# A change to a kernel

A Trainium2 kernel in Tile. Each change is traced through the code before it is run; then its result is given, and at the end why.

## The inputs

From the reference program:

~~~python
D_MODEL = 1024
BATCH = 1
SEQ = 1024
DEPTH = 1
MIX_WIDTH = D_MODEL
MLA_WIDTH = MIX_WIDTH // 2
RET_WIDTH = MIX_WIDTH - MLA_WIDTH
MLA_HEADS = 4
MLA_NOPE_DIM = 128
MLA_ROPE_DIM = 64
MLA_QK_DIM = MLA_NOPE_DIM + MLA_ROPE_DIM
MLA_V_DIM = MLA_WIDTH // MLA_HEADS
MLA_Q_RANK = 256
MLA_KV_RANK = 128
Q_BLOCK = 128
RET_HEADS = 4
RET_HEAD_DIM = RET_WIDTH // RET_HEADS
RET_CHUNK = 128
MEM_TOKENS = 256
CROSS_HEADS = 4
CROSS_HEAD_DIM = D_MODEL // CROSS_HEADS
N_GROUPS = 4
EXPERTS_PER_GROUP = 8
N_EXPERTS = N_GROUPS * EXPERTS_PER_GROUP
TOP_K = 2
EXPERT_FF = 256
ROPE_BASE = 10000.0
EPS = 1e-6
NEG_INF = -1e30
IN_SPLITS = (MLA_Q_RANK, MLA_KV_RANK, MLA_ROPE_DIM, RET_WIDTH, RET_WIDTH, RET_WIDTH, RET_WIDTH)
IN_COLS = sum(IN_SPLITS)
kernel_name = 'hybrid_mla_retention_hmoe_block'
~~~

The reference program's inputs, by name, type and shape:

~~~text
x: float32 [1, 1024, 1024]
mem: float32 [1, 256, 1024]
positions: int32 [1, 1024]
attn_norm_g: float32 [1, 1024]
w_in: float32 [1, 1024, 2496]
mla_q_norm_g: float32 [1, 256]
mla_w_uq: float32 [1, 256, 768]
mla_kv_norm_g: float32 [1, 128]
mla_w_ukv: float32 [1, 128, 1024]
mla_q_qk_g: float32 [1, 192]
mla_k_qk_g: float32 [1, 192]
ret_gn_g: float32 [1, 512]
w_out: float32 [1, 1024, 1024]
cross_norm_g: float32 [1, 1024]
mem_norm_g: float32 [1, 1024]
cross_w_q: float32 [1, 1024, 1024]
cross_w_kv: float32 [1, 1024, 2048]
cross_q_qk_g: float32 [1, 256]
cross_k_qk_g: float32 [1, 256]
cross_w_o: float32 [1, 1024, 1024]
moe_norm_g: float32 [1, 1024]
router_w_group: float32 [1, 1024, 4]
router_b_group: float32 [1, 4]
router_w_expert: float32 [1, 1024, 32]
router_b_expert: float32 [1, 32]
expert_w_gate: float32 [1, 32, 1024, 256]
expert_w_up: float32 [1, 32, 1024, 256]
expert_w_down: float32 [1, 32, 256, 1024]
~~~

## The kernel

This version passes the check below. Parts that the changes do not touch are left out, as marked.

~~~python
import math
from contextlib import ExitStack
import numpy as np
import concourse.bass as bass
import concourse.tile as tile
from concourse import mybir
from concourse._compat import with_exitstack
import concourse._compat as _compat
def _quiet(msg, *args, **kwargs):
    pass
_compat.warn_once_per_call_stack = _quiet
_compat.log.warn_once_per_call_stack = _quiet
# ... lines 13 to 21 left out
OP = mybir.AluOpType
# ... lines 23 to 25 left out
S = 1024
D = 1024
NT = 8
# ... lines 29 to 39 stand in the diff
C1 = 6.28125
C2 = float(np.float32(int((TWO_PI - C1) * 2 ** 22) / 2 ** 22))
C3 = float(np.float32(TWO_PI - C1 - C2))
MAGIC = 1.5 * 2 ** 23
PI_IN = 3.1415925
def shape_constants():
    lg = np.log(1.0 - 2.0 ** (-5.0 - np.arange(NH)))
# ... lines 47 to 51 left out
    c["ident"] = np.eye(128, dtype=np.float32)
    j = np.arange(128)
    c["tri"] = (j[:, None] <= j[None, :]).astype(np.float32)
    c["neg"] = np.where(j[None, :] <= j[:, None], 0.0, -1e30).astype(np.float32)
    c["dec"] = np.stack([dn, up], 1).astype(np.float32).reshape(NT, 128, 2 * NH).transpose(1, 0, 2).copy()
# ... lines 57 to 67 left out
class Layer:
    def __init__(self, tc, a, out, dbg=None, stop=None):
        self.tc, self.nc, self.a, self.out, self.dbg, self.stop = tc, tc.nc, a, out, dbg or {}, stop
    def slot(self, shape, dtype=F32, name="t", bufs=2):
        return self.P.tile(shape, dtype, name=name, tag=name, bufs=bufs)
    def small(self, shape, name, dtype=F32, bufs=2):
        return self.sm.tile(shape, dtype, name=name, tag=name, bufs=bufs)
    def bank(self, role, n=512):
        t = self.ps.tile([128, 512], F32, name="ps_" + role, tag=role, bufs=self.banks[role])
        return t[:, :n]
    def psum(self, **banks):
        assert sum(banks.values()) <= 8
        self.banks = banks
        return self.tc.tile_pool(name="ps_" + "_".join(banks), bufs=1, space=PSUM, reuse_waits="tile")
# ... lines 82 to 86 left out
    def split(self, H, L, src, scale=None):
        nc = self.nc
        if scale is None:
            nc.scalar.activation(H, src, AF.Copy)
            nc.vector.tensor_tensor(L, src, H.bitcast(F32), OP.subtract)
        else:
            nc.scalar.activation(H, src, AF.Copy, scale=scale)
            nc.vector.scalar_tensor_tensor(L, src, scale, H.bitcast(F32), OP.mult, OP.subtract)
    def transposes(self, dst, src, n):
        for i in range(n):
            self.nc.tensor.transpose(dst[:, i * 128:(i + 1) * 128], src[:, i * 128:(i + 1) * 128], self.ident)
    def rsqrt(self, out, v):
        sh = list(v.shape)
        e = self.mhalf[:, :1].to_broadcast(sh) if len(sh) == 2 else self.mhalf[:, :1, None].to_broadcast(sh)
# ... lines 101 to 108 stand in the diff
                dst = dst.rearrange("p (g c) -> p g c", g=s.shape[1])
            self.nc.sync.dma_start(dst, s)
        if gains is None:
            self.split(H[:, :len(srcs), :n], L[:, :len(srcs), :n], raw[:, :len(srcs), :n])
        else:
            for i in range(len(srcs)):
                self.split(H[:, i, :n], L[:, i, :n], raw[:, i, :n], gains[i])
        return [(H[:, i, :n], L[:, i, :n]) for i in range(len(srcs))]
    def wchunk(self, w, n, gain, nk=8):
        r = []
        for k in range(0, nk, 2):
            ks = [k, k + 1] if k + 1 < nk else [k]
            r += self.wpiece([w(i) for i in ks], n, None if gain is None else [gain[:, i:i + 1] for i in ks], "w")
        return r
    def project(self, out, xt, w):
        n = len(w)
        for k in range(n):
            self.mm3(out, xt[k][0], xt[k][1], w[k][0], w[k][1], k == 0, k == n - 1)
    def dump(self, name, ap):
        if name in self.dbg:
            self.nc.sync.dma_start(self.dbg[name], ap)
    def constants(self):
        nc, a, sm = self.nc, self.a, self.sm
        self.ident = sm.tile([128, 128], F32, name="ident", bufs=1)
        nc.sync.dma_start(self.ident, a["c_ident"])
# ... lines 134 to 136 left out
        nc.gpsimd.tensor_tensor(warm, self.mhalf, self.mhalf, OP.mult)
        nc.gpsimd.tensor_tensor(warm, warm, self.mhalf, OP.pow)
        self.gain = {}
# ... lines 140 to 146 stand in the diff
        self.negb = sm.tile([128, 128], BF, name="negb", bufs=1)
        nc.vector.tensor_copy(self.negb, negf)
        self.identb = sm.tile([128, 128], BF, name="identb", bufs=1)
        nc.vector.tensor_copy(self.identb, self.ident)
        self.dec = sm.tile([128, NT, 2, NH], F32, name="dec", bufs=1)
        nc.sync.dma_start(self.dec.rearrange("p t s h -> p t (s h)"), a["c_dec"])
        for g, n in (("mla_q_norm_g", 2), ("mla_kv_norm_g", 1), ("cross_norm_g", 8), ("mem_norm_g", 8)):
            self.load_gain(g, n)
        self.pos_tables()
    def load_gain(self, name, n):
        t = self.sm.tile([128, n], F32, name=name, bufs=1)
        self.nc.sync.dma_start(t, self.a[name][0].rearrange("(k p) -> p k", p=128))
        self.gain[name] = t
    def pos_tables(self):
        nc, a, sm = self.nc, self.a, self.sm
        pi = sm.tile([128, NT], I32, name="posi", bufs=1)
# ... lines 163 to 182 stand in the diff
            nc.vector.scalar_tensor_tensor(fl(red), fl(n), -C3, fl(red), OP.mult, OP.add)
            nc.vector.tensor_scalar(red, red, sh, PI_IN, OP.add, OP.min)
            nc.vector.tensor_scalar(red, red, -PI_IN, None, OP.max)
            nc.scalar.activation(dst, red, AF.Sin)
# ... lines 187 to 190 left out
    def mla_tables(self):
        nc, sm = self.nc, self.sm
        self.rt = {}
        gg = []
        for name in ("mla_q_qk_g", "mla_k_qk_g"):
            g = self.a[name][0]
            gb = self.small([128, 64], "gb")
            nc.sync.dma_start(gb, g[128:192].partition_broadcast(128))
            gn = self.small([128, 1], "gn")
            nc.sync.dma_start(gn, g[0:128][:, None])
            gg.append(gn)
            C = self.tab.tile([128, NT, 2, 32], F32, name="C" + name, bufs=1)
# ... lines 203 to 210 left out
    def split_T(self, src, m, name, bufs):
        H = self.slot([128, 512], F32R, name + "H", bufs)
        L = self.slot([128, 512], F32R, name + "L", bufs)
        self.split(H[:, :m * 128], L[:, :m * 128], src)
        return [(H[:, i * 128:(i + 1) * 128], L[:, i * 128:(i + 1) * 128]) for i in range(m)]
    def to_T(self, src, nblk, name, bufs, role="tr"):
        xt = []
        for b in range(0, nblk, 4):
            m = min(4, nblk - b)
            tr = self.bank(role)
            self.transposes(tr, src[:, b * 128:(b + m) * 128], m)
            xt += self.split_T(tr[:, :m * 128], m, name, bufs)
        return xt
    def to_T1(self, src, m, name, bufs, vector=False, role="tr"):
        tr = self.bank(role)
        self.transposes(tr, src, m)
        t = self.slot([128, 512], F32, name, bufs)
        if vector:
            self.nc.vector.tensor_copy(t[:, :m * 128], tr[:, :m * 128])
        else:
            self.nc.scalar.activation(t[:, :m * 128], tr[:, :m * 128], AF.Copy)
        return [t[:, i * 128:(i + 1) * 128] for i in range(m)]
    def square(self, acc, src, scale=1.0):
        n = 1
        for k in src.shape[1:]:
            n *= k
        junk = self.sm.tile([128, 512], BF, name="junk", tag="junk", bufs=1)
        j = junk[:, :n]
        self.nc.scalar.activation(j, src, AF.Square, accum_out=acc, scale=scale)
    def inv_rms(self, out, ss, n, tag):
        v = self.small(list(ss.shape), "v_" + tag)
# ... lines 242 to 248 stand in the diff
        self.ss1 = sm.tile([128, NT], F32, name="ss1", bufs=1)
        self.ssx = sm.tile([128, NT, 2], F32, name="ssx", bufs=1)
# ... lines 251 to 253 left out
        wc = None
        for tb in range(NT):
            xt = self.wtile("xin")
            nc.sync.dma_start(xt, x[tb * 128:(tb + 1) * 128, :])
            for i in range(2):
                self.square(self.ssx[:, tb, i:i + 1], xt[:, i * 512:(i + 1) * 512])
            self.xT.append(self.to_T(xt, 8, "xT", 2 * NT))
            if tb == 0:
                wc = self.wchunk(lambda k: w_in[k * 128:(k + 1) * 128, 0:448], 448, self.gain["attn_norm_g"])
            if tb in (1, 3, 7):
                t0 = {1: 0, 3: 2, 7: 4}[tb]
                nc.vector.tensor_tensor(self.ss1[:, t0:tb + 1], self.ssx[:, t0:tb + 1, 0], self.ssx[:, t0:tb + 1, 1],
                                        OP.add)
# ... lines 267 to 269 left out
        for tb in range(NT):
# ... lines 271 to 279 left out
    def phase_b(self):
        nc, a, sm = self.nc, self.a, self.sm
        w_in = a["w_in"][0]
        r2 = sm.tile([128, NT], F32, name="r2", bufs=1)
        nc.vector.tensor_tensor(r2, self.r1, self.r1, OP.mult)
        vs = sm.tile([128, NT, NH], F32, name="vs", bufs=1)
        nc.vector.tensor_tensor(vs, self.dec[:, :, 0, :], r2[:, :, None].to_broadcast([128, NT, NH]), OP.mult)
        os = sm.tile([128, NT, NH], F32, name="os", bufs=1)
        nc.vector.tensor_tensor(os, self.dec[:, :, 1, :], self.r1[:, :, None].to_broadcast([128, NT, NH]), OP.mult)
        rh = sm.tile([128, NT], F32, name="rh", bufs=1)
        nc.vector.tensor_scalar(rh, self.r1, 0.5, None, OP.mult)
        for h in range(NH):
            wc = self.wchunk(lambda k: w_in[k * 128:(k + 1) * 128, 448:2496].rearrange(
                "p (g c) -> p g c", g=4)[:, :, h * 128:(h + 1) * 128], 512, self.gain["attn_norm_g"])
            state = self.bank("st")
            mv = self.small([128, NT, 2], "mv")
            sg = [self.slot([128, 4, 128], name="sg", bufs=4) for _ in range(2)]
            mixr = [self.slot([128, 4, 128], name="mixr", bufs=4) for _ in range(2)]
            ssb = None
# ... lines 299 to 305 stand in the diff
                w2 = self.slot([128, 512], name="w2", bufs=3)
                v = w2[:, 256:384]
                nc.scalar.activation(v, p[:, 256:384], AF.Copy, scale=vs[:, tb, h:h + 1])
                y = p[:, :256].rearrange("p (q s c) -> p q s c", q=2, s=2)
                t1 = wk[:, :256].rearrange("p (q s c) -> p q s c", q=2, s=2)
                nc.vector.tensor_tensor(t1, y, self.cos[:, tb, None, None, :].to_broadcast([128, 2, 2, 64]), OP.mult)
                qk = wk[:, 256:].rearrange("p (q s c) -> p q s c", q=2, s=2)
# ... lines 313 to 315 left out
                qkf = wk[:, 256:]
                nc.vector.tensor_tensor(qkf, qkf, wk[:, :256], OP.add)
                tr = self.bank("tr")
                self.transposes(tr, qkf, 2)
                qkT = w2[:, :256]
                nc.scalar.activation(qkT, tr[:, :256], AF.Copy)
                sc = self.bank("sc")
                nc.tensor.matmul(sc[:, :128], qkT[:, 128:], qkT[:, :128], start=True, stop=True)
                sT = w2[:, 384:]
                nc.vector.tensor_tensor(sT, sc[:, :128], self.tri, OP.mult)
                o = sc[:, 128:256]
                if tb:
                    nc.tensor.matmul(o, qkT[:, :128], ssb, start=True, stop=False)
                nc.tensor.matmul(o, sT, v, start=not tb, stop=True)
# ... lines 330 to 336 stand in the diff
                bn = self.small([128, 6], "bn")
                nc.vector.bn_stats(bn, on)
                nc.vector.bn_aggr(mv[:, tb], bn)
            ve = self.small([128, NT], "ve")
            nc.vector.tensor_scalar(ve, mv[:, :, 1], EPS, None, OP.add)
            rs = self.small([128, NT], "rs")
            self.rsqrt(rs, ve)
            nc.vector.tensor_tensor(rs, rs, rh, OP.mult)
            for tb in range(NT):
                on = mixr[tb // 4][:, tb % 4]
                nc.vector.tensor_scalar(on, on, mv[:, tb, 0:1], rs[:, tb:tb + 1], OP.subtract, OP.mult)
                nc.vector.tensor_tensor(on, on, sg[tb // 4][:, tb % 4], OP.mult)
                if tb % 4 == 3:
                    rows = slice((tb - 3) * 128, (tb + 1) * 128)
                    for dst in [self.mrd] + ([self.dbg["mixr"]] if "mixr" in self.dbg else []):
                        nc.sync.dma_start(dst[rows, h * 128:(h + 1) * 128].rearrange("(t p) c -> p t c", p=128),
                                          mixr[tb // 4])
    def rope_mla(self, out, y, tb, name, heads):
        nc = self.nc
        C, Sn = self.rt[name]
# ... lines 357 to 362 left out
    def phase_c(self):
        nc, a, sm = self.nc, self.a, self.sm
# ... lines 365 to 374 left out
        V = []
        def prepare(tb):
# ... lines 377 to 396 left out
            for i in range(2):
                p = self.bank("pj", 384)
                self.project(p, cT[:2], wuq[i])
                p = p.rearrange("p (h c) -> p h c", h=2)
                for h in range(2):
                    self.square(st[:, 2 * i + h:2 * i + h + 1], p[:, h])
                q = self.slot([128, 3, 128], name="qn")
                nc.scalar.activation(q[:, :2], p[:, :, :128], AF.Copy)
                self.rope_mla(q[:, 2].rearrange("p (h s c) -> p h s c", h=2, s=2),
                              p[:, :, 128:].rearrange("p h (s c) -> p h s c", s=2), tb, "mla_q_qk_g", 2)
                tr = self.bank("trp")
                self.transposes(tr, q.rearrange("p k c -> p (k c)"), 3)
                H = self.slot([128, 3, 128], F32R, name="qTH", bufs=4)
                L = self.slot([128, 3, 128], F32R, name="qTL", bufs=4)
                self.split(H, L, tr[:, :384].rearrange("p (k c) -> p k c", k=3))
                qT.append((H, L))
            f = self.small([128, 8], "f8")
            self.inv_rms(f, st, 192, "f8")
            fq = self.small([128, 4], "fq")
# ... lines 416 to 422 stand in the diff
            nc.vector.tensor_tensor(kr, kr1.rearrange("p h s c -> p h (s c)").to_broadcast([128, NH, 64]),
                                    f[:, 4:8, None].to_broadcast([128, NH, 64]), OP.mult)
            tr = self.bank("trp")
            self.transposes(tr, kn.rearrange("p k c -> p (k c)"), 4)
            self.split(KN[0][:, :, tk], KN[1][:, :, tk], tr.rearrange("p (k c) -> p k c", k=4), self.ggn)
            tr = self.bank("trp")
# ... lines 429 to 431 left out
        def attend(tb, qT, fq):
            tk = slice(tb * 128, (tb + 1) * 128)
# ... lines 434 to 436 left out
            po = self.bank("po")
            for h in range(NH):
                i, hh = divmod(h, 2)
                qH, qL = qT[i]
                rows = slice(64 * hh, 64 * hh + 64)
                mx = self.small([128, 4], "mx")
                sc = []
                for g, (k0, k1) in enumerate(groups):
                    s = self.bank("sc")
                    sn = s[:, :k1 - k0]
                    self.mm3(sn, qH[:, hh], qL[:, hh], KN[0][:, h, k0:k1], KN[1][:, h, k0:k1], True, False)
                    self.mm3(sn, qH[rows, 2], qL[rows, 2], KR[0][rows, i, k0:k1], KR[1][rows, i, k0:k1], False,
                             g < ng - 1)
                    if g == ng - 1:
                        nc.tensor.matmul(s[:, k1 - k0 - 128:k1 - k0], self.identb, self.negb, start=False, stop=True)
                    nc.vector.tensor_reduce(mx[:, g:g + 1], sn, axis=AX.X, op=OP.max)
                    sc.append((sn, k0, k1))
                if ng == 2:
                    nc.vector.tensor_tensor(mx[:, 0:1], mx[:, 0:1], mx[:, 1:2], OP.max)
                nb = self.small([128, 1], "nb")
                nc.vector.scalar_tensor_tensor(nb, mx[:, 0:1], -1.0, fq[:, h:h + 1], OP.mult, OP.mult)
# ... lines 458 to 464 stand in the diff
                if ng == 2:
                    nc.vector.tensor_tensor(su[:, 0:1], su[:, 0:1], su[:, 1:2], OP.add)
                rc = self.small([128, 1], "rc")
                nc.vector.reciprocal(rc, su[:, 0:1])
                PT = []
# ... lines 470 to 476 stand in the diff
            oa = self.slot([128, NH, 128], name="oa")
# ... lines 478 to 522 stand in the diff
        self.inv_rms(self.rx1, t, D, "rx1")
    def phase_e0(self):
        nc, a, sm = self.nc, self.a, self.sm
        gg = []
        for name in ("cross_q_qk_g", "cross_k_qk_g"):
            g = self.small([128, 2], "g_" + name, bufs=1)
# ... lines 529 to 533 left out
        for m in range(2):
            mt = self.wtile("mem")
            nc.sync.dma_start(mt, a["mem"][0][m * 128:(m + 1) * 128, :])
            sq = self.small([128, 4], "sqm")
            for i in range(2):
                self.square(sq[:, i:i + 1], mt[:, i * 512:(i + 1) * 512])
            nc.vector.tensor_tensor(sq[:, 2:3], sq[:, 0:1], sq[:, 1:2], OP.add)
# ... lines 541 to 546 left out
        for c in range(4):
            wc = self.wchunk(lambda k: w[k * 128:(k + 1) * 128, c * 512:(c + 1) * 512], 512, self.gain["mem_norm_g"])
            for m in range(2):
                p = self.bank("pj")
                self.project(p, mT[m], wc)
                if c >= 2:
                    v = self.slot([128, 512], F32, "cVn", 4)
                    nc.scalar.activation(v, p, AF.Copy)
                    self.cV[m][c - 2] = v
                    continue
                ph = p.rearrange("p (h c) -> p h c", h=2)
                st = self.small([128, 2], "stk")
                for h in range(2):
                    self.square(st[:, h:h + 1], ph[:, h])
                f = self.small([128, 2], "fk")
                self.inv_rms(f, st, 256, "fk")
                kn = self.slot([128, 2, 256], name="ckn")
                nc.vector.tensor_tensor(kn, ph, f[:, :, None].to_broadcast([128, 2, 256]), OP.mult)
                tr = self.bank("tr")
                self.transposes(tr, kn.rearrange("p h c -> p (h c)"), 4)
                for i in range(4):
                    h, d = 2 * c + i // 2, i % 2
                    ms = slice(m * 128, (m + 1) * 128)
                    self.split(self.cK[h][0][:, d, ms], self.cK[h][1][:, d, ms], tr[:, i * 128:(i + 1) * 128],
                               ggc[:, d:d + 1])
# ... lines 572 to 583 stand in the diff
                for h in range(2):
                    self.square(st[:, h:h + 1], q[:, h * 256:(h + 1) * 256])
                f = self.small([128, 2], "fcq")
                self.inv_rms(f, st, 256, "fcq")
                nc.vector.tensor_scalar(f, f, 1.0 / 16, None, OP.mult)
                qT = self.to_T(q, 4, "qT", 2)
                s = self.bank("sc")
# ... lines 591 to 595 left out
                mx = self.small([128, 2], "cmx")
                nc.vector.tensor_reduce(mx, s.rearrange("p (h c) -> p h c", h=2), axis=AX.X, op=OP.max)
                nb = self.small([128, 2], "cnb")
                nc.vector.scalar_tensor_tensor(nb, mx, -1.0, f, OP.mult, OP.mult)
                su = self.small([128, 2], "csu")
                P = self.slot([128, 512], name="cP")
# ... lines 602 to 605 left out
                rc = self.small([128, 2], "crc")
                nc.vector.reciprocal(rc, su)
                for h in range(2):
                    hs = slice(h * 256, (h + 1) * 256)
                    nc.vector.tensor_scalar(P[:, hs], P[:, hs], rc[:, h:h + 1], None, OP.mult)
                PT = self.to_T1(P, 4, "PT", 2, True, "trb")
                po = self.bank("po")
                for i in range(4):
                    h, d = divmod(i, 2)
                    vs = slice(h * 256 + d * 128, h * 256 + d * 128 + 128)
                    for m in range(2):
                        nc.tensor.matmul(po[:, i * 128:(i + 1) * 128], self.cV[m][c][:, vs], PT[2 * h + m],
                                         start=(m == 0), stop=(m == 1))
                oc = self.slot([128, 512], name="oc")
                nc.scalar.activation(oc, po, AF.Copy)
                for dst in [self.ocd] + ([self.dbg["oc"]] if "oc" in self.dbg else []):
                    nc.sync.dma_start(dst[c * 512:(c + 1) * 512, tb * 128:(tb + 1) * 128].rearrange(
# ... lines 623 to 683 stand in the diff
        t = lambda n, name: M.tile([128, NT, n], F32, name=name, tag="g_" + name, bufs=1)
        bc = lambda ap, n: ap[:, None, :].to_broadcast([128, NT, n])
        col = lambda ap, n: ap.to_broadcast([128, NT, n])
        V = nc.vector
# ... lines 688 to 694 left out
        slot = M.tile([128, 129], F32, name="slot", bufs=1)
        nc.sync.dma_start(slot, a["c_slot"])
        lg = self.logits
        gl, el = lg[:, :, :4], lg[:, :, 4:]
        one = t(1, "one")
        def first_max(oh, z, n, pk, work):
            V.tensor_reduce(one[:, :, 0], z, axis=AX.X, op=OP.max)
# ... lines 702 to 719 left out
        V.tensor_reduce(es, w32, axis=AX.X, op=OP.add)
        V.tensor_tensor(w32, bias[:, 4:].rearrange("p (g e) -> p e g", g=4)[:, None].to_broadcast([128, NT, 8, 4]), ohb,
                        OP.mult)
        V.tensor_reduce(z, w32, axis=AX.X, op=OP.add)
# ... lines 724 to 738 left out
        for i in range(2):
            V.tensor_tensor(w8, es, oh[i], OP.mult)
            V.tensor_reduce(pw[i][:, :, 0], w8, axis=AX.X, op=OP.add)
        V.tensor_tensor(one, pw[0], pw[1], OP.add)
# ... lines 743 to 752 left out
            V.tensor_tensor(B[i][:, :, 1], B[i][:, :, 2], col(pw[i], NE), OP.mult)
        self.dump("B0", B[0].rearrange("p t s e -> p (t s e)"))
# ... lines 755 to 762 stand in the diff
        nc.tensor.matmul(pr, trib, ind.rearrange("p t e -> p (t e)"), start=True, stop=False)
        for t0 in range(NT - 1):
            nc.tensor.matmul(pr[:, (t0 + 1) * NE:], ones, ind[:, t0:t0 + 1].to_broadcast([128, NT - 1 - t0, NE]),
                             start=False, stop=(t0 == NT - 2))
        pc = self.bank("tr")
# ... lines 768 to 770 left out
        V.tensor_reduce(cnt, pc[:, :NE], axis=AX.X, op=OP.max)
        nch = M.tile([128, 1], I32, name="nch", bufs=1)
        V.tensor_scalar(cnt, cnt, float(CAP - 1), 1.0 / CAP, OP.add, OP.mult)
        V.tensor_scalar(nch, cnt, -0.5 + 0.5 / CAP, None, OP.add)
        self.nch = nch
        wr = t(NE, "wr")
        place = [M.tile([128, NT], F32, name="place%d" % i, bufs=1) for i in range(2)]
        for i in range(2):
            V.tensor_tensor(wr, pr.rearrange("p (t e) -> p t e", t=NT), B[i][:, :, 2], OP.mult)
# ... lines 780 to 787 left out
    def lists(self):
        nc, M = self.nc, self.M
        pl = self.bank("py", 3 * NE)
# ... lines 791 to 803 left out
    def overflow(self):
        tc, nc, a, M = self.tc, self.nc, self.a, self.M
        wg, wu, wd = a["expert_w_gate"][0], a["expert_w_up"][0], a["expert_w_down"][0]
        n = nc.values_load(self.nch[0:1, 0:1], min_val=1, max_val=NCHUNK)
        with tc.For_i(1, n):
# ... lines 809 to 813 left out
            with tc.For_i(0, NE) as e:
# ... lines 815 to 822 left out
                raw = [M.tile([128, 8 * FF], F32, name="raw", tag="raw", bufs=RAWB) for _ in range(3)]
# ... lines 824 to 850 left out
    def expert_act(self, p, gate):
        nc, M = self.nc, self.M
# ... lines 853 to 855 left out
        pj = lambda ap: ap.rearrange("t (p j) -> t j p", j=2)
        nc.vector.scalar_tensor_tensor(act, pj(sl), gate, pj(p[:, FF:]), OP.mult, OP.mult)
        return act.rearrange("t j p -> t (j p)")
    def moe(self):
        nc, a, M = self.nc, self.a, self.M
# ... lines 861 to 868 left out
        for e in range(NE):
# ... lines 870 to 873 left out
            raw = [M.tile([128, 8 * FF], F32, name="raw", tag="raw", bufs=RAWB) for _ in range(3)]
# ... lines 875 to 877 left out
            W = []
            for j in range(4):
                H = M.tile([128, 2, 2, FF], F32R, name="H", tag="H", bufs=HB)
                L = M.tile([128, 2, 2, FF], F32R, name="L", tag="L", bufs=HB)
# ... lines 882 to 886 left out
            for j in range(2):
                H = M.tile([128, D], F32R, name="H", tag="H", bufs=HB)
                L = M.tile([128, D], F32R, name="L", tag="L", bufs=HB)
# ... lines 890 to 892 left out
            for b in range(2):
                tr = self.bank("tr")
                self.transposes(tr, xg[:, b * 512:(b + 1) * 512], 4)
                H = M.tile([128, 512], F32R, name="xH", tag="xH", bufs=4)
                L = M.tile([128, 512], F32R, name="xL", tag="xL", bufs=4)
# ... lines 898 to 908 left out
            for i in range(2):
# ... lines 910 to 913 left out
                nc.scalar.activation(y[:, cs], py, AF.Copy)
            nc.gpsimd.indirect_dma_start(out=self.out, out_offset=bass.IndirectOffsetOnAxis(ap=self.idx[:CAP, e:e + 1],
                                                                                         axis=0),
                                         in_=y[:CAP], in_offset=None, compute_op=OP.add)
    def run(self):
        tc = self.tc
        with ExitStack() as es:
            E = es.enter_context
            self.sm = E(tc.tile_pool(name="sm", bufs=1))
            dr = E(tc.tile_pool(name="dr", bufs=1, space=DRAM))
            self.x1d = dr.tile([S, D], F32, name="x1d")
            self.hmd = dr.tile([S, D], F32, name="hmd")
            self.cd = dr.tile([S, 448], F32, name="cd")
            self.mrd = dr.tile([S, 512], F32, name="mrd")
            self.mad = dr.tile([512, S], F32, name="mad")
            self.ocd = dr.tile([D, S], F32, name="ocd")
# ... lines 930 to 935 stand in the diff
                        self.constants()
                        self.phase_a()
# ... lines 938 to 958 stand in the diff
            with pool("M") as self.M, self.psum(ab=2, py=3, tr=3) as self.ps:
                self.route()
# ... lines 961 to 965 left out
_INS = ['x', 'mem', 'positions', 'attn_norm_g', 'w_in', 'mla_q_norm_g', 'mla_w_uq', 'mla_kv_norm_g', 'mla_w_ukv',
        'mla_q_qk_g', 'mla_k_qk_g', 'ret_gn_g', 'w_out', 'cross_norm_g', 'mem_norm_g', 'cross_w_q', 'cross_w_kv',
# ... lines 968 to 985 left out
~~~

## The check

Each version is built for the chip and then run in the instruction-level simulator with its race detector on. The run must end, and the outputs must be finite and agree with the reference within bounds. A version can fail by a data race, a semaphore race, a deadlock, NaN or inf, wrong values, a read of memory that it has not written, or a refusal by the build. The simulator fills memory that was never written with NaN and refuses most reads of bytes that still belong to an earlier tile. Tile gives a tile its slot at its first write; tiles of one tag take their slots in the order in which the code first writes them, while other ready work may be reordered; a deadlock over slots is found when the kernel is built. The race detector takes semaphore waits and drains, with what follows from them, as order. Queue order serves between TensorE's matmuls and transposes, except in the row-tile case below; on another engine it does not order a compute instruction's write after an earlier compute instruction's read, whatever the distance. It also counts as data races, when nothing orders them, two engines on one PSUM bank and 32-partition quadrant, reads included; two matmuls from different row tiles of one tiling mode into one bank and quadrant; and two Pool instructions in which different Q7 cores both read or both write the same 16 partitions, the cores being counted from each operand's start partition. A wait on an engine's compute instruction covers its earlier compute instructions. Most reads of SBUF or PSUM bytes last written under another tensor's name are refused, padding included.

## Change 1, to the kernel above

~~~diff
--- before.py
+++ after.py
@@ -29,11 +29,13 @@
 EPS = 1e-6
 NE = 32
 FF = 256
-CAP = 128
+CAP = 96
 OUT_ROWS = S + 128
 NCHUNK = -(-S // CAP)
 NH = 4
-WB = 4
+WB = 7
+RB = 2
+PB = 3
 RAWB = 8
 HB = 8
 TWO_PI = 2.0 * math.pi
@@ -101,8 +103,8 @@
         self.nc.gpsimd.tensor_tensor(out, v, e, OP.pow)
     def wpiece(self, srcs, n, gains, name):
         raw = self.wtile().rearrange("p (k n) -> p k n", k=2)
-        H = self.W.tile([128, 2, 512], F32R, name="wh", tag="wh", bufs=WB)
-        L = self.W.tile([128, 2, 512], F32R, name="wl", tag="wl", bufs=WB)
+        H = self.W.tile([128, 2, 512], F32R, name="wh", tag="wh", bufs=self.wb)
+        L = self.W.tile([128, 2, 512], F32R, name="wl", tag="wl", bufs=self.wb)
         for i, s in enumerate(srcs):
             dst = raw[:, i, :n]
             if len(s.shape) == 3:
@@ -140,7 +142,7 @@
         self.load_gain("attn_norm_g", 8)
     def late_constants(self):
         nc, a, sm = self.nc, self.a, self.sm
-        self.tri = sm.tile([128, 128], F32, name="tri", bufs=1)
+        self.tri = self.slot([128, 128], F32, "tri", 1)
         nc.sync.dma_start(self.tri, a["c_tri"])
         negf = self.slot([128, 128], name="negf", bufs=1)
         nc.sync.dma_start(negf, a["c_neg"])
@@ -163,20 +165,20 @@
         nc.sync.dma_start(pi, a["positions"][0].rearrange("(t p) -> p t", p=128))
         pf = sm.tile([128, NT], F32, name="posf", bufs=1)
         nc.vector.tensor_copy(pf, pi)
-        fr = sm.tile([128, 64], F32, name="freq", bufs=1)
+        fr = self.slot([128, 64], F32, "freq", 1)
         nc.sync.dma_start(fr, a["c_freq"])
-        ang = self.slot([128, NT, 64], name="ang", bufs=1)
+        ang = self.slot([128, NT, 64], name="wk", bufs=3)
         for t in range(NT):
             nc.vector.tensor_scalar(ang[:, t], fr, pf[:, t:t + 1], None, OP.mult)
         self.cos = self.slot([128, NT, 64], name="cos", bufs=1)
         sn = self.slot([128, NT, 64], name="sn", bufs=1)
         for dst, sh in ((self.cos, math.pi / 2), (sn, 0.0)):
-            n = self.slot([128, NT, 64], name="n", bufs=1)
+            n = self.slot([128, NT, 64], name="wk", bufs=3)
             nc.vector.tensor_scalar(n, ang, 1.0 / TWO_PI, MAGIC + sh / TWO_PI if sh == 0.0 else 0.25, OP.mult, OP.add)
             if sh:
                 nc.vector.tensor_scalar(n, n, MAGIC, None, OP.add)
             nc.vector.tensor_scalar(n, n, MAGIC, None, OP.subtract)
-            red = self.slot([128, NT, 64], name="red", bufs=1)
+            red = self.slot([128, NT, 64], name="wk", bufs=3)
             fl = lambda x: x.rearrange("p t c -> p (t c)")
             nc.vector.scalar_tensor_tensor(fl(red), fl(n), -C1, fl(ang), OP.mult, OP.add)
             nc.vector.scalar_tensor_tensor(fl(red), fl(n), -C2, fl(red), OP.mult, OP.add)
@@ -242,7 +244,7 @@
         self.nc.vector.tensor_scalar(v, ss, 1.0 / n, EPS, OP.mult, OP.add)
         self.rsqrt(out, v)
     def wtile(self, name="raw"):
-        return self.W.tile([128, 1024], F32, name=name, tag="raw", bufs=3)
+        return self.W.tile([128, 1024], F32, name=name, tag="raw", bufs=self.rb)
     def phase_a(self):
         nc, a, sm = self.nc, self.a, self.sm
         x = a["x"][0]
@@ -299,7 +301,7 @@
             for tb in range(NT):
                 p = self.bank("pj")
                 self.project(p, self.xT[tb], wc)
-                tg = self.small([128, 128], "tg")
+                tg = self.slot([128, 128], name="tg")
                 nc.scalar.activation(tg, p[:, 384:512], AF.Tanh, scale=rh[:, tb:tb + 1])
                 nc.vector.scalar_tensor_tensor(sg[tb // 4][:, tb % 4], tg, 1.0, p[:, 384:512], OP.add, OP.mult)
                 wk = self.slot([128, 512], name="wk", bufs=3)
@@ -330,7 +332,7 @@
                 if tb < NT - 1:
                     nc.tensor.matmul(state[:, :128], qkf[:, 128:], v, start=(tb == 0), stop=(tb == NT - 2),
                                      skip_group_check=True)
-                    ssb = self.small([128, 128], "ssb")
+                    ssb = self.slot([128, 128], name="ssb")
                     nc.scalar.activation(ssb, state[:, :128], AF.Copy)
                 on = mixr[tb // 4][:, tb % 4]
                 nc.scalar.activation(on, o, AF.Copy, scale=os[:, tb, h:h + 1])
@@ -416,7 +418,7 @@
             nc.vector.tensor_scalar(fq, f[:, :4], 192 ** -0.5, None, OP.mult)
             for h in range(NH):
                 nc.vector.tensor_scalar(kn[:, h], kn[:, h], f[:, 4 + h:5 + h], None, OP.mult)
-            krt = self.slot([128, 512], name="krt")
+            krt = self.slot([128, 320], name="krt")
             kr1 = krt[:, 256:320].rearrange("p (h s c) -> p h s c", h=1, s=2)
             self.rope_mla(kr1, c[:, None, 384:448].rearrange("p h (s c) -> p h s c", s=2), tb, "mla_k_qk_g", 1)
             kr = krt[:, :256].rearrange("p (h c) -> p h c", h=NH)
@@ -458,7 +460,7 @@
                 su = self.small([128, 2], "su")
                 P = []
                 for g, (sn, k0, k1) in enumerate(sc):
-                    pt = self.slot([128, 512], name="P", bufs=6)
+                    pt = self.slot([128, 512], name="P", bufs=PB)
                     nc.scalar.activation(pt[:, :k1 - k0], sn, AF.Exp, bias=nb, scale=fq[:, h:h + 1],
                                          accum_out=su[:, g:g + 1])
                     P.append(pt)
@@ -470,7 +472,7 @@
                 for g, (sn, k0, k1) in enumerate(sc):
                     n = k1 - k0
                     nc.vector.tensor_scalar(P[g][:, :n], P[g][:, :n], rc, None, OP.mult)
-                    PT += self.to_T1(P[g], n // 128, "PT", 6)
+                    PT += self.to_T1(P[g], n // 128, "PT", PB)
                 for kb in range(nk):
                     nc.tensor.matmul(po[:, h * 128:(h + 1) * 128], V[kb][:, h], PT[kb], start=(kb == 0),
                                      stop=(kb == nk - 1))
@@ -478,45 +480,58 @@
             nc.scalar.activation(oa, po.rearrange("p (h c) -> p h c", h=NH), AF.Copy)
             for dst in [self.mad] + ([self.dbg["mixa"]] if "mixa" in self.dbg else []):
                 nc.sync.dma_start(dst.rearrange("(h v) t -> v h t", h=NH)[:, :, tk], oa)
+        self.sx1 = sm.tile([128, NT, 2], F32, name="sx1", bufs=1)
+        wr = self.out_weights(4)
         pre = [prepare(0)]
         for tb in range(NT):
             if tb + 1 < NT:
                 pre.append(prepare(tb + 1))
             attend(tb, *pre[tb])
-    def phase_d(self):
-        nc, a, sm = self.nc, self.a, self.sm
-        x = a["x"][0]
-        go = sm.tile([128, 8], F32, name="go", bufs=1)
-        nc.vector.memset(go[:, :4], 1.0)
-        nc.sync.dma_start(go[:, 4:8], a["ret_gn_g"][0].rearrange("(k p) -> p k", p=128))
-        self.sx1 = sm.tile([128, NT, 2], F32, name="sx1", bufs=1)
-        w = a["w_out"][0]
-        oT = [None] * NT
-        self.x1T = [[] for _ in range(NT)]
+            if tb < 4:
+                for t in (2 * tb, 2 * tb + 1):
+                    self.out_part(t, wr, self.mrd, "fl")
+            else:
+                if tb == 4:
+                    wa = self.out_weights(0)
+                for t in ((0,), (1, 2), (3, 4), (5,))[tb - 4]:
+                    self.out_part(t, wa, None, "fl")
+        self.wa = wa
+    def out_weights(self, k0):
+        nc, sm = self.nc, self.sm
+        g = None
+        if k0:
+            g = sm.tile([128, 4], F32, name="go", bufs=1)
+            nc.sync.dma_start(g, self.a["ret_gn_g"][0].rearrange("(k p) -> p k", p=128))
+        w = self.a["w_out"][0]
+        return [self.wchunk(lambda k: w[(k0 + k) * 128:(k0 + k + 1) * 128, c * 512:(c + 1) * 512], 512, g, 4)
+                for c in range(2)]
+    def out_part(self, tb, w, ret, role):
+        nc = self.nc
+        rows = slice(tb * 128, (tb + 1) * 128)
+        m = self.slot([128, 512], name="mr", bufs=2)
+        if ret is not None:
+            nc.sync.dma_start(m, ret[rows, :])
+            oT = self.to_T(m, 4, "oT", 1, role)
+        else:
+            nc.sync.dma_start(m.rearrange("v (h t) -> v h t", h=NH),
+                              self.mad.rearrange("(h v) t -> v h t", h=NH)[:, :, rows])
+            oT = self.split_T(m, 4, "oT", 1)
         for c in range(2):
             cols = slice(c * 512, (c + 1) * 512)
-            wc = self.wchunk(lambda k: w[k * 128:(k + 1) * 128, cols], 512, go)
-            for tb in range(NT):
-                rows = slice(tb * 128, (tb + 1) * 128)
-                if c == 0:
-                    ma = self.slot([128, NH, 128], name="ma")
-                    nc.sync.dma_start(ma, self.mad.rearrange("(h v) t -> v h t", h=NH)[:, :, rows])
-                    mr = self.slot([128, 512], name="mr")
-                    nc.sync.dma_start(mr, self.mrd[rows, :])
-                    oT[tb] = self.split_T(ma.rearrange("p h c -> p (h c)"), 4, "oT", 2 * NT)
-                    oT[tb] += self.to_T(mr, 4, "oT", 2 * NT)
-                xr = self.slot([128, 512], name="xr", bufs=4)
-                nc.sync.dma_start(xr, x[rows, cols])
-                p = self.bank("pj")
-                self.project(p, oT[tb], wc)
-                nc.vector.tensor_tensor(xr, p, xr, OP.add)
-                nc.sync.dma_start(self.x1d[rows, cols], xr)
+            xr = self.slot([128, 512], name="xr", bufs=2)
+            nc.sync.dma_start(xr, self.a["x"][0][rows, cols] if ret is not None else self.x1d[rows, cols])
+            p = self.bank(role)
+            self.project(p, oT, w[c])
+            nc.vector.tensor_tensor(xr, p, xr, OP.add)
+            nc.sync.dma_start(self.x1d[rows, cols], xr)
+            if ret is None:
                 self.square(self.sx1[:, tb, c:c + 1], xr)
-                P, self.P = self.P, self.X
-                self.x1T[tb] += self.to_T(xr, 4, "x1T", 2 * NT)
-                self.P = P
                 if "x1" in self.dbg:
                     nc.sync.dma_start(self.dbg["x1"][rows, cols], xr)
+    def phase_d(self):
+        nc, sm = self.nc, self.sm
+        for t in (6, 7):
+            self.out_part(t, self.wa, None, "pj")
         self.rx1 = sm.tile([128, NT], F32, name="rx1", bufs=1)
         t = self.small([128, NT], "t8")
         nc.vector.tensor_tensor(t, self.sx1[:, :, 0], self.sx1[:, :, 1], OP.add)
@@ -572,12 +587,16 @@
     def phase_e(self):
         nc, a, sm = self.nc, self.a, self.sm
         w = a["cross_w_q"][0]
-        for c in range(2):
-            wc = self.wchunk(lambda k: w[k * 128:(k + 1) * 128, c * 512:(c + 1) * 512], 512, self.gain["cross_norm_g"])
-            for tb in range(NT):
-                r = self.rx1[:, tb:tb + 1]
+        wc = [self.wchunk(lambda k: w[k * 128:(k + 1) * 128, c * 512:(c + 1) * 512], 512, self.gain["cross_norm_g"])
+              for c in range(2)]
+        for tb in range(NT):
+            x1 = self.slot([128, D], name="x1")
+            nc.sync.dma_start(x1, self.x1d[tb * 128:(tb + 1) * 128, :])
+            x1T = self.to_T(x1, 8, "x1T", 4)
+            r = self.rx1[:, tb:tb + 1]
+            for c in range(2):
                 p = self.bank("pj")
-                self.project(p, self.x1T[tb], wc)
+                self.project(p, x1T, wc[c])
                 q = self.slot([128, 512], name="cq")
                 nc.scalar.activation(q, p, AF.Copy, scale=r)
                 st = self.small([128, 2], "stq")
@@ -623,61 +642,53 @@
                         "(k p) t -> p k t", p=128), oc.rearrange("p (k t) -> p k t", k=4))
     def phase_f(self):
         nc, a, sm = self.nc, self.a, self.sm
-        gb = self.wtile("gmoe")
+        gb = self.slot([128, D], F32, "gmoe", 1)
         nc.sync.dma_start(gb, a["moe_norm_g"][0].partition_broadcast(128))
-        wr = sm.tile([128, 8, 36], F32, name="wr", bufs=1)
+        wr = self.slot([128, 8, 36], F32, "wr", 1)
         nc.sync.dma_start(wr[:, :, :4], a["router_w_group"][0].rearrange("(p k) n -> p k n", k=8))
         nc.sync.dma_start(wr[:, :, 4:], a["router_w_expert"][0].rearrange("(p k) n -> p k n", k=8))
         self.logits = sm.tile([128, NT, 36], F32, name="logits", bufs=1)
         w = a["cross_w_o"][0]
-        oT = [None] * NT
-        x2 = [None] * NT
+        wc = [self.wchunk(lambda k: w[k * 128:(k + 1) * 128, c * 512:(c + 1) * 512], 512, None) for c in range(2)]
         s2 = sm.tile([128, NT, 3], F32, name="s2", bufs=1)
         r2 = sm.tile([128, NT], F32, name="rx2", bufs=1)
-        for c in range(2):
-            cols = slice(c * 512, (c + 1) * 512)
-            wc = self.wchunk(lambda k: w[k * 128:(k + 1) * 128, cols], 512, None)
-            for tb in range(NT):
-                rows = slice(tb * 128, (tb + 1) * 128)
-                if c == 0:
-                    oT[tb] = []
-                    for i in range(2):
-                        oc = self.slot([128, 4, 128], name="ocl", bufs=4)
-                        nc.sync.dma_start(oc, self.ocd[i * 512:(i + 1) * 512, rows].rearrange("(k p) t -> p k t", p=128))
-                        oT[tb] += self.split_T(oc.rearrange("p k t -> p (k t)"), 4, "oT", 2 * NT)
-                if c == 0:
-                    x2[tb] = self.slot([128, D], F32, "x2", 10)
-                xr = x2[tb][:, cols]
-                nc.sync.dma_start(xr, self.x1d[rows, cols])
+        for tb in range(NT):
+            rows = slice(tb * 128, (tb + 1) * 128)
+            oT = []
+            for i in range(2):
+                oc = self.slot([128, 4, 128], name="ocl", bufs=4)
+                nc.sync.dma_start(oc, self.ocd[i * 512:(i + 1) * 512, rows].rearrange("(k p) t -> p k t", p=128))
+                oT += self.split_T(oc.rearrange("p k t -> p (k t)"), 4, "oT", 4)
+            x2 = self.slot([128, D], F32, "x2", 3)
+            nc.sync.dma_start(x2, self.x1d[rows, :])
+            for c in range(2):
+                cols = slice(c * 512, (c + 1) * 512)
                 p = self.bank("pj")
-                self.project(p, oT[tb], wc)
-                nc.vector.tensor_tensor(xr, p, xr, OP.add)
-                self.square(s2[:, tb, c:c + 1], xr)
-                if c == 0:
-                    continue
-                nc.sync.dma_start(self.out[rows, :], x2[tb])
-                if "x2" in self.dbg:
-                    nc.sync.dma_start(self.dbg["x2"][rows, :], x2[tb])
-                nc.vector.tensor_tensor(s2[:, tb, 2:3], s2[:, tb, 0:1], s2[:, tb, 1:2], OP.add)
-                self.inv_rms(r2[:, tb:tb + 1], s2[:, tb, 2:3], D, "rx2")
-                hm = self.slot([128, 8, 128], F32, "hm", 3)
-                for i in range(2):
-                    ks = slice(4 * i, 4 * i + 4)
-                    nc.vector.scalar_tensor_tensor(hm[:, ks], x2[tb].rearrange("t (p k) -> t k p", k=8)[:, ks],
-                                                   r2[:, tb:tb + 1], gb.rearrange("t (p k) -> t k p", k=8)[:, ks],
-                                                   OP.mult, OP.mult)
-                hmf = hm.rearrange("t k p -> t (k p)")
-                nc.sync.dma_start(self.hmd[rows, :], hmf)
-                pl = self.bank("pl")
-                for i in range(2):
-                    tr = self.bank("tr")
-                    self.transposes(tr, hmf[:, i * 512:(i + 1) * 512], 4)
-                    hT = self.slot([128, 512], F32, "hT", 4)
-                    nc.scalar.activation(hT, tr, AF.Copy)
-                    for k in range(4):
-                        nc.tensor.matmul(pl[:, :36], hT[:, k * 128:(k + 1) * 128], wr[:, 4 * i + k], start=(i + k == 0),
-                                         stop=(i + k == 4))
-                nc.vector.tensor_copy(self.logits[:, tb], pl[:, :36])
+                self.project(p, oT, wc[c])
+                nc.vector.tensor_tensor(x2[:, cols], p, x2[:, cols], OP.add)
+                self.square(s2[:, tb, c:c + 1], x2[:, cols])
+            nc.sync.dma_start(self.out[rows, :], x2)
+            if "x2" in self.dbg:
+                nc.sync.dma_start(self.dbg["x2"][rows, :], x2)
+            nc.vector.tensor_tensor(s2[:, tb, 2:3], s2[:, tb, 0:1], s2[:, tb, 1:2], OP.add)
+            self.inv_rms(r2[:, tb:tb + 1], s2[:, tb, 2:3], D, "rx2")
+            hm = self.slot([128, 8, 128], F32, "hm", 2)
+            for i in range(2):
+                ks = slice(4 * i, 4 * i + 4)
+                nc.vector.scalar_tensor_tensor(hm[:, ks], x2.rearrange("t (p k) -> t k p", k=8)[:, ks],
+                                               r2[:, tb:tb + 1], gb.rearrange("t (p k) -> t k p", k=8)[:, ks],
+                                               OP.mult, OP.mult)
+            hmf = hm.rearrange("t k p -> t (k p)")
+            nc.sync.dma_start(self.hmd[rows, :], hmf)
+            pl = self.bank("pl")
+            for i in range(2):
+                hT = self.to_T1(hmf[:, i * 512:(i + 1) * 512], 4, "hT", 3)
+                for k in range(4):
+                    nc.tensor.matmul(pl[:36, :128], wr[:, 4 * i + k], hT[k], start=(i + k == 0), stop=(i + k == 4))
+            lT = self.slot([36, 128], F32, "lT", 2)
+            nc.scalar.activation(lT, pl[:36, :128], AF.Copy)
+            nc.tensor.transpose(pl[:, 256:292], lT, self.ident[:36, :36])
+            nc.vector.tensor_copy(self.logits[:, tb], pl[:, 256:292])
         self.dump("logits", self.logits.rearrange("p t n -> p (t n)"))
     def route(self):
         nc, a, M = self.nc, self.a, self.M
@@ -755,8 +766,10 @@
         self.dump("B1", B[1].rearrange("p t s e -> p (t s e)"))
         ind = M.tile([128, NT, NE], BF, name="ind", bufs=1)
         V.tensor_tensor(ind, B[0][:, :, 2], B[1][:, :, 2], OP.add)
+        tri = M.tile([128, 128], F32, name="tri", bufs=1)
+        nc.sync.dma_start(tri, a["c_tri"])
         trib = M.tile([128, 128], BF, name="trib", bufs=1)
-        V.tensor_tensor(trib, self.tri, self.ident, OP.subtract)
+        V.tensor_tensor(trib, tri, self.ident, OP.subtract)
         ones = M.tile([128, 128], BF, name="ones", bufs=1)
         V.memset(ones, 1.0)
         pr = self.bank("ab", NT * NE)
@@ -930,6 +943,7 @@
             self.ixd = dr.tile([128, NE], I32, name="ixd")
             self.gtd = dr.tile([128, NE], F32, name="gtd")
             pool = lambda name: tc.tile_pool(name=name, bufs=1, reuse_waits="tile")
+            self.wb, self.rb = WB, RB
             with pool("W") as self.W:
                 with pool("tab") as self.tab:
                     with pool("A") as self.P, self.psum(pj=3, tr=2, sc=2, st=1) as self.ps:
@@ -938,21 +952,22 @@
                         self.phase_b()
                     if self.stop == "b":
                         return
-                    with pool("C") as self.P, self.psum(pj=1, trp=1, sc=3, tr=2, po=1) as self.ps:
+                    with pool("C") as self.P, self.psum(pj=2, trp=1, sc=2, tr=1, po=1, fl=1) as self.ps:
                         self.phase_c()
                 if self.stop == "c":
                     return
-                with pool("X") as self.X:
-                    with pool("D") as self.P, self.psum(pj=4, tr=4) as self.ps:
-                        self.phase_d()
-                    if self.stop == "d":
-                        return
-                    with pool("E") as self.P, self.psum(pj=2, tr=2, sc=2, trb=1, po=1) as self.ps:
-                        self.phase_e0()
-                        self.phase_e()
+                with pool("D") as self.P, self.psum(pj=4, tr=4) as self.ps:
+                    self.phase_d()
+                if self.stop == "d":
+                    return
+            self.wb, self.rb = 8, 3
+            with pool("W2") as self.W:
+                with pool("E") as self.P, self.psum(pj=2, tr=2, sc=2, trb=1, po=1) as self.ps:
+                    self.phase_e0()
+                    self.phase_e()
                 if self.stop == "e":
                     return
-                with pool("F") as self.P, self.psum(pj=4, tr=3, pl=1) as self.ps:
+                with pool("F") as self.P, self.psum(pj=3, tr=3, pl=2) as self.ps:
                     self.phase_f()
                 if self.stop == "f":
                     return
~~~

### Trace

1. Inventory, in diff order.
- Constants: `CAP` 128→96, `NCHUNK` 8→11, `WB` 4→7, new `RB = 2`, `PB = 3`.
- `wpiece`: tags `wh`/`wl` take `self.wb`; `wtile` takes `self.rb`.
- `tri`, `freq`, `tg`, `ssb` move from `sm` to the phase pool; `ang`, `n`, `red` share tag `wk` with 3 slots.
- `krt` 512→320 columns; `P` and `PT` 6→3 slots.
- `phase_c` gains `sx1`, `out_weights` and `out_part`; tags `mr`, `oTH`, `oTL`, `xr`, bank `fl`.
- `phase_d` keeps only token blocks 6, 7 and `rx1`.
- `phase_e`: loops swapped, `x1` reloaded from `x1d`, 8 weight pieces held.
- `phase_f`: loops swapped, router product transposed through `lT`.
- `route`: `tri` reloaded in pool M.
- `run`: `wb`/`rb` set, pool `W2`, new bank splits.

2. Attributes. Is `self.wb` set before use? `self.wb, self.rb = WB, RB` stands before `pool("W")`, and `= 8, 3` before `W2`. Bank sums: C has 2+1+2+1+1+1 = 8; D 8; E 8; F 3+3+2 = 8. The assert holds.

3. Tag `wk` in `pos_tables`. First pass: `ang` slot 0, `n` slot 1, `red` slot 2. Second pass: `n` needs slot 1, whose last reader is the C3 step, earlier in code. `red` needs slot 2, freed by the first Sin. `ang` stays live until the second -C1 step, and never needs a fourth slot. All are 2048 bytes, as is phase B's `wk`. No cycle.

4. `tri` lives in pool A. Its printed phase B reader, `tensor_tensor(sT, sc[:, :128], self.tri, OP.mult)`, runs inside A. The reader after A closes is replaced: `tri = M.tile(...)` is loaded from `c_tri` before `trib`. `self.ident` remains in `sm`.

5. Weight slots in phase C. `out_weights(4)` calls `wchunk(..., 4)` twice, with k = 0 and 2: 4 pieces. The `wuq` and kv weights come from lines left out. `cT[:2], wuq[i]` implies 2 pieces for `wuq`; the kv matrix is rank 128 by 1024 columns, one two-source piece or two pieces. With 3 pieces, 3+4 = 7 fits exactly; with 4 held it would deadlock. `WB = 4` fitted both, so it does not decide, and the printed lines show no fourth piece.

6. At tb = 4, `wa` asks for 4 more. The last use of `wr` is `out_part(7, ...)` at tb = 3, earlier in code, so 4 slots come free while 3 stay with `prepare`. Slots come from a free pool, so a slot still held for `prepare(7)` need not be taken. After tb = 7 `self.wa` is used in D while W is open.

7. Gains. `g` is [128,4] for k0 = 4 and `gain[:, i:i+1]` has i = 0..3. The row source is `(k0 + k) * 128`, rows 512..1023, matching retention. For k0 = 0 the gain is None, equal to the former 1.0. Both lambdas run at once inside `wchunk`, so `c` is current.

8. Coverage of `out_part`. Retention: tb 0..3 gives t 0..7. MLA: tb 4 gives 0; 5 gives 1, 2; 6 gives 3, 4; 7 gives 5; D gives 6, 7. Each t has `attend(t)` before it, so `mad[:, :, rows]` has been written. All of `x1d` is written by the first pass and reread by the second: does a DMA read overtake the DMA write? The Trainium skill (DMA: Bandwidth & Descriptors) says a shared queue does not order them and that the completion semaphore must be waited on. `x1d`, `mrd` and `mad` are `dr.tile` objects, whose accesses Tile tracks, and it generates those waits.

9. `out_part` slots. Bank `fl` has one slot: transposes, read by the split; then project c=0, read by the add; then c=1. Each release precedes the next first write. `oTH`/`oTL` have one slot, released by project c=1 before the next split. `xr` has two slots and its readers (add, store, square) end without needing a later `xr`. `sx1[:, tb, c]` is written for all 8×2 in the MLA pass, before `phase_d` adds the columns.

10. Attend with fewer buffers. The largest tb has ng = 2: `sc` holds 2 banks of 2, `P` 2 of 3, `PT` 2 of 3; `tr` is one bank, copied out before the next transposes. `prepare`'s `trp` is unchanged. `krt` uses columns 0..319 in print; lines 429 to 431 are left out.

11. Space in C. W is 2·4096 + 7·8192 = 65536 bytes against 45056 before. Known C items: `P`/`PT` save 12 KiB and `krt` 1.5 KiB; `mr`, `oT`, `xr` add 12 KiB. Growth is about 19 KiB, `sm` moves aside. KN, KR, V and others are allocated in omitted lines, so the total cannot be formed. This stays a risk.

12. Phase A space: xT holds 64 KiB, W 64 KiB, and A sheds 6 KiB of temporaries. Phase E: W2 is 12 + 64 = 76 KiB, while the X pool's 64 KiB goes.

13. Phase E. 2 chunks × 4 pieces = 8 = `wb`. `phase_e0` pieces are freed earlier in code. `x1T` yields 2 tiles per tb of 4 slots; `x1T` has 8 pairs for `wc[c]`'s 8.

14. Phase F, 8 pieces again. Per tb: two `ocl` tiles, two `oT` pairs of 4. `x2` is loaded whole, each half added in place, stored after both. `gb` and `wr` each have one slot loaded once.

15. Router product. `matmul(pl[:36, :128], wr[:, 4*i+k], hT[k])`: stationary [128,36], moving [128,128], output [36,128]. start at i=k=0 only; stop at i=1, k=3 only. `lT` copies it, all 36 partitions. `transpose(pl[:, 256:292], lT, ident[:36,:36])` gives [128,36], 144 bytes inside the bank. Does its start clearing harm the group? PSUM — Partial Sum Buffer in the Trainium skill says bits are cleared, not data, and the group is closed and read. Conflict on the bank? matmul → ACT read → transpose → DVE read is a dependency chain through `lT`, and Tile serializes same-bank pairs of two engines within a tile. The K=36 transpose cannot overlap the K=128 matmuls of its own tb; the next tb may use the other `pl` bank.

16. `CAP = 96`. For count 96, 191/96 − 0.4948 = 1.495 → 1; for 97, 2 − 0.4948 = 1.505 → 2: chunk counts are right. The scatter uses `idx[:CAP]` and `y[:CAP]`. `transposes(tr, xg...)` wants 128 rows of `xg`; whether rows 96..127 are filled is in omitted lines. The overflow loop may now run; its body is omitted too.

17. Weighing. No printed line yields a fault. The riskiest new accesses are the `x1d` reread, closed by Tile's tracking of the `dr.tile`, and the seven `wh` slots, closed by the release of `wr` at tb = 3. Remaining risk: space in C, a fourth held piece, and the 96-row path. The forecast is a pass.

Verdict before the run: it passes the check (chance of passing: 74 in 100).

### Result

The version passed the check.

## Why change 1 passed

A near version deadlocked:

~~~text
DeadlockException: Deadlock detected!
Tile x1_6795 (needed by I-6796, InstDMACopy from kernel.py::594) is waiting for a slot of tag 'x1' (without tag= or offset=, a tile's tag is its name) of pool 'E' (bufs=2); all of that tag's slots are held by x1_6395, x1_6595.
Tile wh_6187 (needed by I-6191, InstActivation from kernel.py::95) is waiting for a slot of tag 'wh' (without tag= or offset=, a tile's tag is its name) of pool 'W' (bufs=7); all of that tag's slots are held by wh_6124, wh_6133, wh_6142, wh_6151, wh_6160, wh_6169, wh_6178.
[cut]
~~~

From that version to this one:

~~~diff
--- before.py
+++ after.py
@@ -104,6 +104,6 @@
     def wpiece(self, srcs, n, gains, name):
         raw = self.wtile().rearrange("p (k n) -> p k n", k=2)
-        H = self.W.tile([128, 2, 512], F32R, name="wh", tag="wh", bufs=WB)
-        L = self.W.tile([128, 2, 512], F32R, name="wl", tag="wl", bufs=WB)
+        H = self.W.tile([128, 2, 512], F32R, name="wh", tag="wh", bufs=self.wb)
+        L = self.W.tile([128, 2, 512], F32R, name="wl", tag="wl", bufs=self.wb)
         for i, s in enumerate(srcs):
             dst = raw[:, i, :n]
@@ -245,5 +245,5 @@
         self.rsqrt(out, v)
     def wtile(self, name="raw"):
-        return self.W.tile([128, 1024], F32, name=name, tag="raw", bufs=RB)
+        return self.W.tile([128, 1024], F32, name=name, tag="raw", bufs=self.rb)
     def phase_a(self):
         nc, a, sm = self.nc, self.a, self.sm
@@ -944,4 +944,5 @@
             self.gtd = dr.tile([128, NE], F32, name="gtd")
             pool = lambda name: tc.tile_pool(name=name, bufs=1, reuse_waits="tile")
+            self.wb, self.rb = WB, RB
             with pool("W") as self.W:
                 with pool("tab") as self.tab:
@@ -960,4 +961,6 @@
                 if self.stop == "d":
                     return
+            self.wb, self.rb = 8, 3
+            with pool("W2") as self.W:
                 with pool("E") as self.P, self.psum(pj=2, tr=2, sc=2, trb=1, po=1) as self.ps:
                     self.phase_e0()
~~~

The weak place is `phase_e`. Its `wc` list now runs `wchunk` for both values of `c` before the token loop. Each call makes 4 pieces (k = 0, 2, 4, 6), and each piece takes one `wh` and one `wl` slot. `self.project(p, x1T, wc[c])` reads both chunks for every `tb`, so all 8 pieces stay live until the last block. `phase_f` does the same with `cross_w_o`.

The line that keeps it right is `self.wb, self.rb = 8, 3`, together with `pool("W2")` and `bufs=self.wb` in `wpiece`.

The near version used `WB`, which is 7, in pool `W` for these phases too. Its message shows `wh_6187` waiting for a slot of tag `wh` (bufs=7), with seven tiles from `wh_6124` to `wh_6178` holding them all. That tile is likely the eighth piece: the first block's second projection needs it, while the seven are needed by later blocks. The wait on `x1` is likely a consequence, since blocks that cannot finish keep both `x1` slots.

The deciding rule comes from the code and the message: tiles of one tag that are live together must not exceed its `bufs`. Phase C can live with 7 because `wr` ends at `tb` = 3, before `wa` is written.

On a chip. No chip run of this version is shown, and a pass in the simulator leaves that open.

The trace in hindsight. The forecast was right. Step 13 decided it: two chunks of four pieces equal `wb` = 8, and the pieces of `phase_e0` end earlier in code. Step 14 counts the same eight for `phase_f`. 

Step 17 names the `x1d` reread and the seven `wh` slots of phase C as riskiest and leaves out the exact fit of 8 in `W2`, which is where the near version broke. Steps 5, 11 and 16 rested on left-out lines. The pass settles, for the build and the simulator, that no fourth held piece blocks phase C, that its pools fit, and that the 96-row path passes on the check's inputs. Whether the overflow loop ran is not shown.

To carry over. When a loop swap makes every block use all weight chunks, count the pieces live together in each phase and compare that with the tag's `bufs` in the pool open there; a count that fits one phase says nothing of the next.
